# A change to a kernel

A Trainium2 kernel in raw Bass. Each change is traced through the code before it is run; then its result is given, and at the end why.

## The inputs

From the reference program:

~~~python
D_MODEL = 1024
BATCH = 1
SEQ = 512
DEPTH = 1
D_MIX = D_MODEL
D_A = D_MIX // 2
D_B = D_MIX - D_A
HEAD_DIM = 64
N_GROUPS_A = D_A // HEAD_DIM
N_GROUPS_B = D_B // HEAD_DIM
K_SHORT = 3
K_CONFORMER = 31
K_FFN = 3
D_FF = 2816
D_IN = 3 * D_A + 2 * D_B
RMS_EPS = 1e-6
LN_EPS = 1e-5
DEPTH_2 = 2
CHUNK = 64
N_MIXERS = 2
RET_HEADS = 4
RET_DK = D_MODEL // RET_HEADS
RET_DV = 2 * RET_DK
RET_QK = RET_HEADS * RET_DK
RET_VW = RET_HEADS * RET_DV
ROPE_BASE = 10000.0
ATT_HEADS = 16
ATT_DH = D_MODEL // ATT_HEADS
PAST_CHUNKS = 8
BAND_PAST = PAST_CHUNKS * CHUNK
BAND = (PAST_CHUNKS + 1) * CHUNK
MAX_REL = 256
REL_TABLE = MAX_REL + CHUNK
D_FF_2 = 4 * D_MODEL
EPS = 1e-6
_drawn_inputs = setup_inputs
def setup_inputs(seed=0):
    out = dict(first_inputs(seed))
    for name, value in second_inputs(seed + 1).items():
        if name != "x":
            out[name + "_2"] = value
    return out
def setup_inputs(seed=0):
    import zlib
    import numpy as np
    out = dict(_drawn_inputs(seed))
    spreads = {}
    factors = {'ln_b_b': 4.739,
     'ret_gn_g_2': 13.802,
     'att_rel_bias_2': 64.0,
     'mlp_norm_g_2': 4.615,
     'att_w_in_2': 3.485,
     'att_w_out_2': 3.43}
    for name, (base, spread) in spreads.items():
        noise = np.random.default_rng([zlib.crc32(name.encode()), seed]).standard_normal(out[name].shape)
        drawn = base * np.exp(spread * noise) if base else spread * noise
        out[name] = __import__('jax').numpy.asarray(drawn.astype(out[name].dtype))
    for name, factor in factors.items():
        out[name] = (out[name] * factor).astype(out[name].dtype)
    return out
~~~

## The kernel

This version passes the check below. Parts that the changes do not touch are left out, as marked.

~~~python
from contextlib import ExitStack
import concourse.bass as bass
from concourse import mybir
import numpy as np
F32 = mybir.dt.float32
F32R = mybir.dt.float32r
ALU = mybir.AluOpType
ACT = mybir.ActivationFunctionType
P = 128
SEQ = 512
D = 1024
KT = D // P
ST = SEQ // P
HALF = 128
FF = 2816
D_A = 512
TAPS = 31
PADC = TAPS // 2
UPW = SEQ + 2 * PADC
RET_HEADS = 4
ATT_HEADS = 16
MLP_CHUNKS = 4
# ... lines 23 to 27 left out
MASKED = -3.0e38
MIX_UNITS = 20
ROWS = {}
# ... lines 31 to 40 left out
FIRST_TAP = [0, 0, TENSOR_TAPS + POOL_TAPS, TENSOR_TAPS + POOL_TAPS]
MIX_IN_BLOCKS = MIX_UNITS // 2
# ... lines 43 to 49 left out
CONV_BANK = [5, 4, 5, 4]
# ... lines 51 to 54 left out
BY_KEY = [0, 640, 1024, 512]
BY_QUERY = [0, 1024, 128, 512]
PACKED = 1280
TURNED = ((4, 0, 512), (5, 512, 512), (6, 1024, 256))
# ... lines 59 to 64 stand in the diff
class Count:
    def __init__(self):
        self.n, self.turn, self.per = 0, None, 0
    def value(self, off=0):
        return self.n + off if self.turn is None else self.turn * self.per + (self.n + off)
    def beyond(self, k):
        return self.turn is not None or self.n > k
# ... lines 72 to 75 left out
        self.block, self.unit = Count(), Count()
        self.latest = None
    def made(self, sem, k=1):
        self.of[sem].n += k
        self.latest = sem
        return k
    def next(self, sem, k=1):
        self.of[sem].n += k
        return self.of[sem].value()
    def now(self, sem):
        return self.of[sem].value()
    def own(self):
        return self.latest, self.of[self.latest].value()
    def repeat(self, turns, body):
        every = [*self.of.values(), self.block, self.unit]
        before = [x.n for x in every]
        body(0)
        per = [x.n - b for x, b in zip(every, before)]
        if turns == 1:
            return
        with self.engine.Fori(1, turns) as i:
            for x, b, p in zip(every, before, per):
                x.n, x.per, x.turn = b, p, i
            body(i)
        for x, b, p in zip(every, before, per):
            assert x.n - b == p
            x.n, x.turn = b + turns * p, None
def build(nc, phases, x_in, w_in, w_out, w_gate, w_up, w_down, ret_w_in, ret_w_out, att_w_in,
# ... lines 104 to 107 left out
    with ctx:
        def sb(name, shape, dt=F32):
            return ctx.enter_context(nc.sbuf_tensor(name, shape, dt))
# ... lines 111 to 113 left out
        hh = sb("hid_hi", [P, KT, SEQ], F32R)
        hl = sb("hid_lo", [P, KT, SEQ], F32R)
        raw = sb("raw", [P, 2, 2048])
        wh = sb("w_hi", [P, 2, 2048], F32R)
# ... lines 118 to 123 stand in the diff
        kh, kl = k_parts[:, 0:2, :], k_parts[:, 2:4, :]
        av = sb("att_v", [P, ST, 512], F32R)
        pth = sb("probs_t_hi", [P, PACKED], F32R)
        ptl = sb("probs_t_lo", [P, PACKED], F32R)
        r_bc = sb("r_bc", [P, SEQ])
# ... lines 129 to 133 left out
        cols = sb("cols", [P, 64])
        with ExitStack() as early:
            work = early.enter_context(nc.sbuf_tensor("work", [P, 8448], F32))
            tap_w = early.enter_context(nc.sbuf_tensor("tap_w", [P, 4, 2, P], F32))
        sb("work_in_attention", [P, 7176])
        ko = sb("k_odd", [P, 4, SEQ], F32R)
        ps = ctx.enter_context(nc.psum_tensor("ps", [P, 8, SEQ], F32))
# ... lines 141 to 143 left out
        ms, root, rc, t4 = (cols[:, 4 * k:4 * k + 4] for k in range(4))
# ... lines 145 to 148 left out
        def part(at, *shape):
            n = int(np.prod(shape))
            v = work[:, at:at + n]
            return v if len(shape) == 1 else v.rearrange("p (a b) -> p a b", a=shape[0])
# ... lines 153 to 162 left out
        gpad, gconv, gact, hval = part(3072, 2, SEQ + 2), part(4100, 2, SEQ), part(5124, 2, SEQ), part(6148, 2, SEQ)
        cos, sin, decay = part(0, SEQ), part(512, SEQ), part(1024, RET_HEADS, SEQ)
        sg, o_sb, ptf = part(3072, 4, SEQ), part(5120, ST, SEQ), part(7168, PACKED)
# ... lines 166 to 171 stand in the diff
        def prow(name, r):
            at, n = ROWS[name]
            assert r < n if isinstance(r, int) else True
            if isinstance(r, int):
                return prm[:, at + r:at + r + 1]
            return prm[:, bass.ds(r + at, 1)]
        sems = []
        def sem(name):
            sems.append(ctx.enter_context(nc.semaphore(name)))
# ... lines 181 to 186 stand in the diff
        unit_taken = sem("unit_taken")
        x_added = sem("x_added")
        x_ready = sem("x_ready")
        hid_ready = sem("hid_ready")
        hi_made = sem("hi_made")
        curve_made = sem("curve_made")
        to_hi = sem("to_hi")
# ... lines 194 to 204 left out
        dve_step = sem("dve_step")
# ... lines 206 to 235 left out
        mix_ready = sem("mix_ready")
        turned_before_att = 4 * RET_HEADS if "ret" in phases else 0
# ... lines 238 to 244 stand in the diff
                return ("final", "final_norm_g_2", 0)
            return {"ffn": ("norm", "norm_ffn_g", 0), "ret": ("double", "mix_norm_g_2", 0),
                    "mlp0": ("norm", "mlp_norm_g_2", 0), "att": ("norm", "mix_norm_g_2", 8),
                    "mlp1": ("norm", "mlp_norm_g_2", 8)}[phases[k]]
        @block.sync
        def _(sp):
# ... lines 251 to 258 stand in the diff
                src = matrix.rearrange("(k p) f -> p k f", p=P)[:, rows, wide]
                sp.dma_start(dst, src).then_inc(w_landed[slot], c.made(w_landed[slot], 16))
                c.block.n += 1
# ... lines 262 to 264 left out
            def outs_k8(matrix, k0, nk=KT):
                for b in range(4):
                    load(matrix, k0, nk, 256 * b, 256)
            for f in phases:
# ... lines 269 to 281 left out
                    def chunk(i, tiles=8):
                        for b in range(tiles // 2):
                            load(w_gate, 0, KT, i * 1024 + 256 * b, 256)
                            load(w_up, 0, KT, i * 1024 + 256 * b, 256)
                        outs_k8(w_down, i * 8, tiles)
                    c.repeat(2, chunk)
                    chunk(2, 6)
                if f == "ret":
                    def head(h):
# ... lines 291 to 294 left out
                        for c0 in (4096, 4352):
                            load(ret_w_in, 0, KT, h * 512 + c0, 256)
# ... lines 297 to 319 stand in the diff
            sp.wait_ge(out_stored, 16 * KT)
        @block.gpsimd
        def _(pool):
            c = Counts(pool, sems)
            nc.gpsimd.memset(ones[:, :], 1.0).then_inc(ones_set, 1)
            def low_half(slot, half, signal=w_lo, tiles=slice(None)):
                cut = (slice(None), slot, tiles, slice(HALF * half, HALF * (half + 1)))
                view = [t[:, :, :].rearrange("p s (k c) -> p s k c", c=256)[cut] for t in (wl, raw, wh)]
                nc.gpsimd.tensor_tensor(view[0], view[1], view[2].bitcast(F32), ALU.subtract).then_inc(signal, c.made(signal))
# ... lines 329 to 343 left out
            def short_filter(t):
# ... lines 345 to 352 left out
                nc.gpsimd.tensor_tensor(y, y, r_bc[:, :], ALU.mult).then_inc(short_ready, c.made(short_ready))
            for signal, tiles in ((first_lo, slice(0, KT // 2)), (w_lo, slice(KT // 2, KT))):
                for half in range(2):
                    if signal is first_lo:
                        pool.wait_ge(w_hi, c.next(w_hi))
                    low_half(0, half, signal, tiles)
            for u in range(2, MIX_UNITS):
                next_half(u // 2 % 2, u % 2)
                if u in PARTS_BEHIND:
# ... lines 362 to 368 stand in the diff
        @block.tensor
        def _(pe):
            c = Counts(pe, sems)
            banks = [4]
            def product(o, a, b, first, last):
# ... lines 374 to 385 stand in the diff
                w = weights(slot, 256)
                for k in range(nk):
                    if between and k == nk // 2:
                        between()
                    a = [t[:, k, HALF * half:HALF * (half + 1)] for t in w]
                    mm = product(ps[:, c.unit.n % banks[0], :], a, [t[:, k, :] for t in rhs], k == 0, k == nk - 1)
                mm.then_inc(unit_done, c.made(unit_done))
# ... lines 393 to 399 stand in the diff
                    if ready and m == 0:
                        pe.wait_ge(ready, c.next(ready))
                    if last and (m, k) == (0, 3):
                        pe.wait_ge(*last)
                    f = half + 2 * m
                    a = [t[:, k, P * f:P * (f + 1)] for t in w]
                    bank = (2 * half if bank0 is None else bank0) + m
                    mm = product(ps[:, bank, :], a, [t[:, k0 + k, :] for t in rhs], k == 0, k == 3)
                mm.then_inc(unit_done, c.made(unit_done))
# ... lines 409 to 415 stand in the diff
                    s = 2 * half + m
                    for k in range(KT):
                        a = [t[:, k, P * s:P * (s + 1)] for t in lhs]
                        mm = product(ps[:, c.unit.n % banks[0], 256 * m:256 * (m + 1)], a, [t[:, k, :] for t in w],
                                     k == 0, k == KT - 1)
                mm.then_inc(unit_done, c.made(unit_done))
# ... lines 422 to 428 stand in the diff
                for s in (2 * half, 2 * half + 1):
                    for k in range(4):
                        a = [t[:, n // 2 * 4 + k, P * s:P * (s + 1)] for t in X]
                        mm = product(ps[:, s, :], a, [t[:, k, :] for t in w], n < 2 and k == 0, n >= 2 and k == 3)
                mm.then_inc(unit_done, c.made(unit_done))
# ... lines 434 to 469 left out
            X, H = (xh, xl), (hh, hl)
            def unit_pair(rhs, nk=KT, order=None, ready=None, fresh=False, across=False, between=None, early=None):
                order = order or list(range(nk))
                late = nk // 2
                for part in (order[:-late], order[-late:]):
                    for n in range(2):
                        if between and n and part[0] != order[0]:
                            between()
                        first = part[0] == order[0]
                        if first:
# ... lines 480 to 491 stand in the diff
                            if n == 0:
                                pe.wait_ge(ready, c.next(ready))
                            a = [t[:, k, HALF * half:HALF * (half + 1)] for t in w]
                            mm = product(ps[:, (c.unit.n + n) % banks[0], :], a, [t[:, k, :] for t in rhs],
                                         k == order[0], k == order[-1])
                        if not first:
                            mm.then_inc(unit_done, c.made(unit_done))
# ... lines 499 to 512 left out
            for f in phases:
# ... lines 514 to 545 left out
                    def chunk(i, tiles=8, first=False):
                        if first:
                            first_units(order, plain=True)
                        for _ in range(4 if first else 0, 2 * tiles):
                            unit8(X)
                        unit_pair(H, tiles, ready=hid_ready)
                        for _ in range(6):
                            unit8(H, tiles)
# ... lines 554 to 557 left out
                if f == "ret":
                    def head(h, first=False):
# ... lines 560 to 591 left out
                        for j in range(4):
                            for i in range(ST):
                                mm = nc.tensor.transpose(ps[:, 4 + j, P * i:P * (i + 1)],
                                                         o_sb[:, i, P * j:P * (j + 1)], ident[:, :])
                            mm.then_inc(turned, c.made(turned))
                        unit8(X)
                        unit4(H, 0, ready=hid_ready, fresh=2)
                        for _ in range(3):
                            unit4(H, 0)
                    head(0, True)
# ... lines 602 to 618 stand in the diff
                        slot0 = (c.unit.n - n) // 2 % 2
                        unit8(X, slot=(slot0 + n % 2) % 2, half=n // 2, ahead=(1, 2, 0, 1)[n], between=between)
                    def unit4_narrow(n):
# ... lines 622 to 718 left out
        def _(act):
# ... lines 720 to 727 left out
            def convert(n=1):
                for _ in range(n):
                    place = c.of[w_hi]
                    halves = place.n
# ... lines 732 to 741 stand in the diff
                convert()
            def make_root():
                act.wait_ge(to_curve, c.next(to_curve))
                nc.scalar.activation(root, ms, ACT.Sqrt).then_inc(curve_made, c.made(curve_made))
            def make_roots():
                act.wait_ge(to_curve, c.next(to_curve))
                nc.scalar.activation(ps[:, 5, :], ps[:, 4, :], ACT.Sqrt).then_inc(curve_made, c.made(curve_made))
# ... lines 749 to 761 stand in the diff
                if kind == "final":
                    nc.scalar.activation(x[:, d, :], x[:, d, :], ACT.Copy, scale=prow(name, row + d)).then_inc(hi_made, c.made(hi_made))
                    return
                nc.scalar.activation(x[:, d, :], x[:, d, :], ACT.Copy, scale=prow("norm_final_g", d)).then_inc(act_step, c.made(act_step))
                act.wait_ge(act_step, c.now(act_step))
                nc.scalar.activation(xh[:, d, :], x[:, d, :], ACT.Copy, scale=prow(name, row + d)).then_inc(hi_made, c.made(hi_made))
                nc.scalar.activation(square_bank(place, 1), x[:, d, :], ACT.Square).then_inc(curve_made, c.made(curve_made))
            def out_units8(prepare=None):
                for d in range(KT):
                    if d < KT - 1:
                        after_unit()
                    if prepare:
                        act.wait_ge(unit_taken, c.unit.value(0 if d < KT - 1 else 1))
                        prep(d, d, *prepare)
                after_unit()
# ... lines 777 to 801 left out
            def load_bias(h):
                for p0, n in ((0, 448), (64, SEQ)):
                    act.dma_start(bias[p0:p0 + 64, h % 4, 0:n], bias_dram[h, p0:p0 + 64, 0:n]).then_inc(bias_landed[h % 4], 16)
# ... lines 805 to 821 left out
            for f in phases:
# ... lines 823 to 895 left out
                if f == "ret":
# ... lines 897 to 938 left out
                    head(0)
                    head(1)
# ... lines 941 to 957 stand in the diff
                    chunk(MLP_CHUNKS - 1, nxt)
                if f == "att":
                    banks[0] = 2
                    make_root()
                    def qk_done(n):
                        act.wait_ge(unit_done, c.next(unit_done))
                        c.unit.n += 1
                        convert((1, 0, 2, 1)[n])
                    def qk_hi(n, later=0):
                        act.wait_ge(unit_taken, c.unit.value(-later))
# ... lines 968 to 1076 left out
        def _(dve):
# ... lines 1078 to 1080 left out
            def bank():
                return ps[:, c.unit.n % banks[0], :]
# ... lines 1083 to 1128 left out
            def factor():
                spread_factor()
                V.tensor_copy(r_bc[:, :], ps[:, 5, :]).then_inc(dve_step, c.made(dve_step))
                dve.wait_ge(dve_step, c.now(dve_step))
            def input_lo(d, name, row):
                dve.wait_ge(hi_made, c.next(hi_made))
                V.scalar_tensor_tensor(xl[:, d, :], x[:, d, :], prow(name, row + d), xh[:, d, :].bitcast(F32),
                                       ALU.mult, ALU.subtract).then_inc(x_ready, c.made(x_ready))
            def start_sums(prepare):
# ... lines 1138 to 1148 stand in the diff
                    add_squares(r_bc, 1, stats_in if last else dve_step)
                else:
                    add_squares(ssq, 0, stats_in if last else dve_step)
# ... lines 1152 to 1171 stand in the diff
                    V.tensor_tensor(x[:, d, :], x[:, d, :], bank(), ALU.add).then_inc(unit_taken, c.made(unit_taken))
                    if prepare:
                        finish_tile(NATURAL, d, prepare)
                    c.unit.n += 1
            def out_units4(prepare=None, between=None):
                for n, d in enumerate(K4_ORDER):
                    half, m = n // 2 % 2, n % 2
                    if m == 0:
                        dve.wait_ge(unit_done, c.next(unit_done))
# ... lines 1181 to 1196 left out
            def hid_lo(k, src):
                dve.wait_ge(hi_made, c.next(hi_made))
                V.tensor_tensor(hl[:, k, :], src, hh[:, k, :].bitcast(F32), ALU.subtract).then_inc(hid_ready, c.made(hid_ready))
# ... lines 1200 to 1218 left out
            for f in phases:
# ... lines 1220 to 1354 left out
                if f == "ret":
# ... lines 1356 to 1461 left out
                    def v_unit(n):
                        dve.wait_ge(unit_done, c.next(unit_done))
                        dve.wait_ge(hi_made, c.next(hi_made))
                        for s in (2 * n - 4, 2 * n - 3):
                            i = V.scalar_tensor_tensor(hl[:, 4 + s, :], ps[:, s, :], rc[:, s:s + 1], hh[:, 4 + s, :].bitcast(F32),
                                                       ALU.mult, ALU.subtract)
                            if s % 2:
                                i.then_inc(unit_taken, c.made(unit_taken, 3 if n == 2 else 1))
# ... lines 1470 to 1472 left out
                    head(0, first=True)
                    head(1)
# ... lines 1475 to 1497 stand in the diff
                    factor()
                    def value_lo():
                        dve.wait_ge(unit_done, c.next(unit_done))
                        dve.wait_ge(hi_made, c.next(hi_made))
                        half = c.unit.n % 2
# ... lines 1503 to 1630 left out
    half = D // RET_HEADS // 2
# ... lines 1632 to 1640 left out
def program(nc, a, phases=PHASES):
# ... lines 1642 to 1665 left out
~~~

## The check

Each version is built for the chip and then run in the instruction-level simulator with its race detector on. The run must end, and the outputs must be finite and agree with the reference within bounds. A version can fail by a data race, a semaphore race, a deadlock, NaN or inf, wrong values, a read of memory that it has not written, or a refusal by the build. The simulator fills memory that was never written with NaN and refuses most reads of bytes that still belong to an earlier tile.

## Change 1, to the kernel above

~~~diff
--- before.py
+++ after.py
@@ -59,6 +59,12 @@
 SCORES = {0: (2, 0), 2: (2, 128), 3: (3, 0), 1: (6, 256)}
 K4_ORDER = [0, 2, 1, 3, 4, 6, 5, 7]
 NATURAL = list(range(KT))
+QUARTERS = ("b11", "b21", "t1", "b22", "t2", "t3", "t4")
+BLOCK_KINDS = {"mix": ["raw"] * 14, "ffn": ["raw"] * 34, "ret": ["raw"] * 32, "att": ["raw"] * 16,
+               "mlp0": (["raw"] * 4 + list(QUARTERS)) * MLP_CHUNKS, "mlp1": (["raw"] * 4 + list(QUARTERS)) * MLP_CHUNKS}
+ADDED_TO = {"b11": (0, 0), "b21": (0, 0), "t1": (1, 1), "b22": (1, 0), "t2": (1, 0), "t3": (1, 1), "t4": (0, 1)}
+IN_A = ("b11", "t2", "t3", "t4")
+LAST_TILES = [4, 6, 5, 7, 0, 2, 1, 3]
 def taps_after(u):
     g = u - FIRST_TAP_UNIT
     return range(g, min(g + 1, TENSOR_TAPS)) if g >= 0 else range(0)
@@ -118,6 +124,9 @@
         wl = sb("w_lo", [P, 2, 2048], F32R)
         with ExitStack() as early:
             pieces = early.enter_context(nc.sbuf_tensor("filter_pieces", [P, 17 * SEQ], F32))
+        with ExitStack() as early:
+            combined = early.enter_context(nc.sbuf_tensor("combined", [P, 6144], F32R))
+            down_0 = early.enter_context(nc.sbuf_tensor("down_0", [P, 2048], F32))
         qh = sb("q_hi", [P, 2, SEQ], F32R)
         ql = sb("q_lo", [P, 2, SEQ], F32R)
         k_parts = sb("k_parts", [P, 4, SEQ], F32R)
@@ -166,6 +175,24 @@
         final_square = part(5124, SEQ)
         def square_bank(place, which):
             return ps[:, 4 + 2 * (place % 2) + which, :]
+        down = [down_0[:, :], part(2048, 2048), part(4096, 2048), part(0, 2048)]
+        down_of = {"b11": down[0], "b22": down[2], "b21": down[3], "t1": down[0], "t3": down[1]}
+        even_sq, a12_sq = part(7172, SEQ), part(7684, 256)
+        combined_hi, combined_lo = (combined[:, at:at + 3072].rearrange("p (n k c) -> p n k c", n=3, k=4) for at in (0, 3072))
+        in_psum = ps[:, 4:8, :]
+        def operand(kind, k):
+            if kind in ("b21", "t4"):
+                cut = slice(0, 256) if kind == "b21" else slice(256, 512)
+                return hh[:, k, cut], hl[:, k, cut]
+            if kind in ("t1", "t2"):
+                cut = slice(0, 256) if kind == "t1" else slice(256, 512)
+                return hh[:, 4 + k, cut], hl[:, 4 + k, cut]
+            n = ("b11", "t3", "b22").index(kind)
+            return combined_hi[:, n, k, :], combined_lo[:, n, k, :]
+        def halves_of(block, half):
+            return block.rearrange("p (k c) -> p k c", c=256)[:, :, HALF * half:HALF * (half + 1)]
+        def psum_half(half):
+            return in_psum.rearrange("p b (k c) -> p (b k) c", c=256)[:, :, HALF * half:HALF * (half + 1)]
         bias, probs, mixed = part(0, 4, SEQ), part(2048, 2, PACKED), [part(4608, SEQ), part(5124, SEQ)]
         def av_part(s, which):
             return av[:, s, :].rearrange("p (h c d) -> p h c d", h=4, c=2)[:, :, which, :]
@@ -181,6 +208,21 @@
             return sems[-1]
         w_landed = [sem(f"w_landed{i}") for i in range(2)]
         bias_landed = [sem(f"bias_landed{i}") for i in range(4)]
+        down_landed = [sem(f"down_landed{i}") for i in range(4)]
+        t1_made = sem("t1_made")
+        t1_copied = sem("t1_copied")
+        t2_made = sem("t2_made")
+        t3_made = sem("t3_made")
+        t_lo = sem("t_lo")
+        even_made = sem("even_made")
+        s3_made = sem("s3_made")
+        s3_hi = sem("s3_hi")
+        odd_made = sem("odd_made")
+        s_made = sem("s_made")
+        s_hi = sem("s_hi")
+        a11_ready = sem("a11_ready")
+        a12_ready = sem("a12_ready")
+        s_ready = sem("s_ready")
         w_hi = sem("w_hi")
         w_lo = sem("w_lo")
         unit_done = sem("unit_done")
@@ -238,7 +280,17 @@
         pt_before_att = ST * RET_HEADS if "ret" in phases else 0
         qk_before_att = 2 * RET_HEADS if "ret" in phases else 0
         block = ctx.enter_context(nc.Block())
-        n_blocks = sum({"mix": 14, "ffn": 34, "ret": 32, "mlp0": 32, "att": 16, "mlp1": 32}[f] for f in phases)
+        plan = [kind for f in phases for kind in BLOCK_KINDS[f]]
+        n_blocks = len(plan)
+        raw_blocks = [b for b in range(n_blocks) if plan[b] == "raw"]
+        lows = [0]
+        for kind in plan:
+            for _ in range(2):
+                lows.append(lows[-1] + (kind not in ("t2", "t4")))
+        def turn_of(b):
+            return plan[:b].count(plan[b])
+        def begins(f):
+            return sum(len(BLOCK_KINDS[g]) for g in phases[:phases.index(f)])
         def next_prep(f):
             k = phases.index(f) + 1
             if k == len(phases):
@@ -251,8 +303,10 @@
             c = Counts(sp, sems)
             def load(matrix, k0, nk, c0, width):
                 slot = c.block.n % 2
-                if c.block.beyond(1):
+                if c.block.turn is not None:
                     sp.wait_ge(w_lo, 2 * c.block.value(-1))
+                elif c.block.n > 1:
+                    sp.wait_ge(w_lo, lows[2 * raw_blocks[c.block.n - 2] + 2])
                 dst = raw[:, slot, 0:nk * width].rearrange("p (k c) -> p k c", k=nk)
                 rows = slice(k0, k0 + nk) if isinstance(k0, int) else bass.ds(k0, nk)
                 wide = slice(c0, c0 + width) if isinstance(c0, int) else bass.ds(c0, width)
@@ -297,23 +351,42 @@
                         outs_k4(ret_w_out, h * 4)
                     c.repeat(RET_HEADS, head)
                 if f == "att":
-                    def group(g):
+                    for g in range(4):
                         for c0 in (0, 1024, 2048):
                             load(att_w_in, 0, KT, g * 256 + c0, 256)
-                    def group_pair(gp):
-                        group(gp * 2)
-                        group(gp * 2 + 1)
-                    c.repeat(2, group_pair)
                     outs_k4(att_w_out, 0)
                     outs_k4(att_w_out, 4)
                 if f in ("mlp0", "mlp1"):
                     m = int(f[-1])
-                    def chunk(i, m=m):
+                    def load_quarter(i, q, rows, cols, turn):
+                        src = w2[m].rearrange("(k p) f -> p k f", p=P)
+                        sp.dma_start(down[q].rearrange("p (k c) -> p k c", k=4),
+                                     src[:, i * 8 + rows:i * 8 + 8:2, 512 * cols:512 * (cols + 1)]).then_inc(down_landed[q], 16)
+                    def load_quarters(i):
+                        turn = MLP_CHUNKS * m + i
+                        here = begins(f) + 11 * (i - 1)
+                        if i == 0:
+                            sp.wait_ge(unit_done, 2 * begins(f))
+                        else:
+                            sp.wait_ge(w_lo, lows[2 * (here + 4 + QUARTERS.index("t1")) + 2])
+                            sp.wait_ge(t1_copied, turn)
+                        load_quarter(i, 0, 0, 0, turn)
+                        if i:
+                            sp.wait_ge(t2_made, 4 * turn)
+                        load_quarter(i, 3, 1, 0, turn)
+                        if i:
+                            sp.wait_ge(t3_made, 2 * turn)
+                            sp.wait_ge(w_lo, lows[2 * (here + 4 + QUARTERS.index("t3")) + 2])
+                        load_quarter(i, 1, 0, 1, turn)
+                        load_quarter(i, 2, 1, 1, turn)
+                    for i in range(MLP_CHUNKS):
                         for b in range(4):
+                            if i and b == 2:
+                                load_quarters(i)
                             load(w1[m], 0, KT, i * 1024 + 256 * b, 256)
-                        outs_k8(w2[m], i * 8)
-                    c.repeat(MLP_CHUNKS, chunk)
-            assert c.block.n == n_blocks
+                        if i == 0:
+                            load_quarters(0)
+            assert c.block.n == len(raw_blocks)
             for ready, n in enumerate(OUT_BY_SP):
                 sp.wait_ge(out_ready, ready + 1)
                 sp.dma_start(out[P * n:P * (n + 1), :], x[:, n, :]).then_inc(out_stored, 16)
@@ -362,7 +435,28 @@
                     long_part(*PARTS_BEHIND[u])
                 if u in SHORT_BEHIND:
                     short_filter(SHORT_BEHIND[u])
-            c.repeat((n_blocks - MIX_IN_BLOCKS) // 2, pair)
+            plain = (plan + ["b11"]).index("b11") - 4
+            c.repeat((plain - MIX_IN_BLOCKS) // 2, pair)
+            for b in range(plain, n_blocks):
+                kind = plan[b]
+                for half in range(2):
+                    c.next(w_hi)
+                    if kind in ("t2", "t4"):
+                        continue
+                    pool.wait_ge(w_hi, 2 * b + half + 1)
+                    source = raw[:, raw_blocks.index(b) % 2, :] if kind == "raw" else down_of[kind]
+                    nc.gpsimd.tensor_tensor(halves_of(wl[:, b % 2, :], half), halves_of(source, half),
+                                            halves_of(wh[:, b % 2, :], half).bitcast(F32), ALU.subtract).then_inc(
+                        w_lo, c.made(w_lo))
+                if kind == "b11":
+                    pool.wait_ge(w_lo, lows[2 * b + 2])
+                    pool.wait_ge(down_landed[1], 16 * (turn_of(b) + 1))
+                    for cut in (slice(0, 1024), slice(1024, 2048)):
+                        nc.gpsimd.tensor_tensor(down[0][:, cut], down[1][:, cut], down[0][:, cut], ALU.subtract).then_inc(t1_made, 1)
+                if kind == "b22":
+                    pool.wait_ge(t1_made, 2 * (turn_of(b) + 1))
+                    for cut in (slice(0, 1024), slice(1024, 2048)):
+                        nc.gpsimd.tensor_tensor(down[1][:, cut], down[2][:, cut], down[1][:, cut], ALU.subtract).then_inc(t3_made, 1)
             pool.wait_ge(r_copied, 1)
             for n in OUT_BY_POOL:
                 nc.gpsimd.tensor_tensor(x[:, n, :], x[:, n, :], r_bc[:, :], ALU.mult).then_inc(pool_ready, 1)
@@ -374,12 +468,15 @@
                 nc.tensor.matmul(o, a[0], b[0], start=first, stop=False, skip_group_check=True)
                 nc.tensor.matmul(o, a[0], b[1], start=False, stop=False, skip_group_check=True)
                 return nc.tensor.matmul(o, a[1], b[0], start=False, stop=last, skip_group_check=True)
+            def low(ahead):
+                n = c.unit.value(ahead)
+                return lows[n] if isinstance(n, int) else n
             def weights(slot, width):
                 return [t[:, slot, :].rearrange("p (k c) -> p k c", c=width) for t in (wh, wl)]
             def unit8(rhs, nk=KT, fresh=None, slot=None, half=None, ahead=1, between=None):
                 slot = c.unit.n // 2 % 2 if slot is None else slot
                 half = c.unit.n % 2 if half is None else half
-                pe.wait_ge(w_lo, c.unit.value(ahead))
+                pe.wait_ge(w_lo, low(ahead))
                 others = banks[0] - 1 if fresh is None else fresh
                 if c.unit.beyond(others):
                     pe.wait_ge(unit_taken, c.unit.value(-others))
@@ -393,7 +490,7 @@
                 c.unit.n += 1
             def unit4(rhs, k0, ready=None, fresh=1, bank0=None, last=None):
                 slot, half = c.unit.n // 2 % 2, c.unit.n % 2
-                pe.wait_ge(w_lo, c.unit.value(1))
+                pe.wait_ge(w_lo, low(1))
                 pe.wait_ge(unit_taken, c.unit.value(-fresh))
                 w = weights(slot, 512)
                 for m, k in [(m, k) for tiles in ((0, 1, 2), (3,)) for m in range(2) for k in tiles]:
@@ -409,7 +506,7 @@
                 c.unit.n += 1
             def unit_v(lhs):
                 slot, half = c.unit.n // 2 % 2, c.unit.n % 2
-                pe.wait_ge(w_lo, c.unit.value(2 - half))
+                pe.wait_ge(w_lo, low(2 - half))
                 pe.wait_ge(unit_taken, c.unit.value(1 - banks[0]))
                 w = weights(slot, 256)
                 for m in range(2):
@@ -422,7 +519,7 @@
                 c.unit.n += 1
             def unit_value(n):
                 slot, half = c.unit.n // 2 % 2, c.unit.n % 2
-                pe.wait_ge(w_lo, c.unit.value(2 - half))
+                pe.wait_ge(w_lo, low(2 - half))
                 if n < 2:
                     pe.wait_ge(unit_taken, c.unit.value(n - 2))
                 w = weights(slot, 512)
@@ -480,12 +577,12 @@
                             if early:
                                 pe.wait_ge(early, n + 1)
                             else:
-                                pe.wait_ge(w_lo, c.unit.value(1 + (2 * n if across else n)))
+                                pe.wait_ge(w_lo, low(1 + (2 * n if across else n)))
                             others = 1 if fresh else banks[0] - 1 - n
                             if c.unit.beyond(others):
                                 pe.wait_ge(unit_taken, c.unit.value(-others))
                         elif early:
-                            pe.wait_ge(w_lo, c.unit.value(1 + n))
+                            pe.wait_ge(w_lo, low(1 + n))
                         slot, half = (c.unit.n // 2 + n) % 2 if across else c.unit.n // 2 % 2, 0 if across else n
                         w = weights(slot, 256)
                         for k in part:
@@ -602,17 +699,41 @@
                     c.repeat(RET_HEADS - 1, head)
                     order = K4_ORDER
                 if f in ("mlp0", "mlp1"):
+                    def quarter(kind, turn, half, banks_of):
+                        if kind in ("t2", "t4"):
+                            pe.wait_ge(t_lo, 4 * turn + (1 if kind == "t2" else 3) + half)
+                        else:
+                            pe.wait_ge(w_lo, low(1))
+                        back = {"b11": 4, "b21": 4, "t2": 8}.get(kind, 2)
+                        pe.wait_ge(unit_taken, c.unit.value(1 - back))
+                        w = weights(c.unit.n // 2 % 2, 512)
+                        bank = banks_of["a" if kind in IN_A else "c"][half]
+                        opens, ends = kind in ("b11", "b21", "t1"), kind in ("b21", "b22", "t4")
+                        ready = {"b11": a11_ready, "b21": a12_ready, "t4": a12_ready}.get(kind, s_ready)
+                        for m in range(2):
+                            for k in range(4):
+                                if half == 0 and m == 0:
+                                    pe.wait_ge(ready, 4 * turn + k + 1)
+                                d = P * (half + 2 * m)
+                                mm = product(ps[:, bank, 256 * m:256 * (m + 1)], [t[:, k, d:d + P] for t in w], operand(kind, k),
+                                             opens and m == 0 and k == 0, ends and k == 3)
+                        mm.then_inc(unit_done, c.made(unit_done))
+                        c.unit.n += 1
                     def chunk(i, first=False):
+                        turn = MLP_CHUNKS * int(f[-1]) + i
                         if first:
                             first_units(order, plain=True)
                         for _ in range(4 if first else 0, 8):
                             unit8(X)
-                        unit_pair(H, ready=hid_ready)
-                        for _ in range(6):
-                            unit8(H)
+                        n = c.unit.n
+                        banks_of = {"a": (n % 4, (n + 1) % 4), "c": ((n + 2) % 4, (n + 3) % 4)}
+                        for kind in QUARTERS:
+                            for half in range(2):
+                                quarter(kind, turn, half, banks_of)
                     chunk(0, True)
-                    c.repeat(MLP_CHUNKS - 1, chunk)
-                    order = NATURAL
+                    for i in range(1, MLP_CHUNKS):
+                        chunk(i)
+                    order = LAST_TILES
                 if f == "att":
                     banks[0] = 2
                     def qk_unit(n, between=None):
@@ -732,10 +853,26 @@
                     if place.turn is None and halves >= 2 * n_blocks:
                         return
                     slot, half = halves // 2 % 2, halves % 2
-                    act.wait_ge(w_landed[slot], place.value(-(halves % 4)) * 4 + 16)
-                    cut = (slice(None), slot, slice(None), slice(HALF * half, HALF * (half + 1)))
-                    view = [t[:, :, :].rearrange("p s (k c) -> p s k c", c=256)[cut] for t in (wh, raw)]
-                    nc.scalar.activation(view[0], view[1], ACT.Copy).then_inc(w_hi, c.made(w_hi))
+                    kind = "raw" if place.turn is not None else plan[halves // 2]
+                    if kind == "raw":
+                        r = raw_blocks.index(halves // 2) if place.turn is None else None
+                        at = place.value(-(halves % 4)) * 4 + 16 if r is None else 16 * (r // 2 + 1)
+                        act.wait_ge(w_landed[slot if r is None else r % 2], at)
+                        source = halves_of(raw[:, slot if r is None else r % 2, :], half)
+                    else:
+                        turn = turn_of(halves // 2)
+                        source = psum_half(half) if kind in ("t2", "t4") else halves_of(down_of[kind], half)
+                    if kind in ("b11", "b21", "b22"):
+                        act.wait_ge(down_landed[{"b11": 0, "b21": 3, "b22": 2}[kind]], 16 * (turn + 1))
+                    if kind == "t1":
+                        act.wait_ge(t1_made, 2 * (turn + 1))
+                    if kind == "t3":
+                        act.wait_ge(t3_made, 2 * (turn + 1))
+                    if kind in ("t2", "t4"):
+                        act.wait_ge(t2_made, 4 * turn + (2 if kind == "t2" else 4))
+                        if half:
+                            act.wait_ge(t_lo, 4 * turn + (1 if kind == "t2" else 3))
+                    nc.scalar.activation(halves_of(wh[:, slot, :], half), source, ACT.Copy).then_inc(w_hi, c.made(w_hi))
             def after_unit():
                 act.wait_ge(unit_done, c.next(unit_done))
                 c.unit.n += 1
@@ -749,13 +886,13 @@
             def hi_of(dst, src):
                 act.wait_ge(to_hi, c.next(to_hi))
                 nc.scalar.activation(dst, src, ACT.Copy).then_inc(hi_made, c.made(hi_made))
-            def prep(d, place, kind, name, row):
+            def prep(d, place, kind, name, row, bank=None):
                 if kind == "norm":
                     nc.scalar.activation(xh[:, d, :], x[:, d, :], ACT.Copy, scale=prow(name, row + d)).then_inc(hi_made, c.made(hi_made))
                 last = kind == "final" and place == KT - 1
                 signal = last_square if last else curve_made
-                nc.scalar.activation(final_square if last else square_bank(place, 0), x[:, d, :], ACT.Square).then_inc(
-                    signal, c.made(signal))
+                nc.scalar.activation(final_square if last else square_bank(place, 0) if bank is None else ps[:, bank, :],
+                                     x[:, d, :], ACT.Square).then_inc(signal, c.made(signal))
                 if kind == "norm":
                     return
                 act.wait_ge(signal, c.now(signal))
@@ -941,17 +1078,52 @@
                     head(2)
                     head(3, nxt)
                 if f in ("mlp0", "mlp1"):
+                    def even_tile(j):
+                        act.wait_ge(unit_taken, c.unit.value(0))
+                        nc.scalar.activation(ps[:, 4, 0:256], hval[:, 0, 0:256], ACT.Square)
+                        nc.scalar.activation(even_sq, hval[:, 0, :], ACT.Square)
+                        nc.scalar.activation(combined_hi[:, 0, j, :], hval[:, 0, 0:256], ACT.Square).then_inc(even_made, c.made(even_made))
+                        act.wait_ge(s3_made, c.next(s3_made))
+                        nc.scalar.activation(combined_hi[:, 1, j, :], ps[:, 4, 256:512], ACT.Copy).then_inc(s3_hi, c.made(s3_hi))
+                    def odd_tile(j):
+                        act.wait_ge(unit_taken, c.unit.value(0))
+                        nc.scalar.activation(ps[:, 5, :], hval[:, 1, :], ACT.Square)
+                        nc.scalar.activation(a12_sq, hval[:, 1, 0:256], ACT.Square)
+                        nc.scalar.activation(hh[:, j, :], hval[:, 1, :], ACT.Square).then_inc(odd_made, c.made(odd_made))
+                        act.wait_ge(s_made, c.next(s_made))
+                        nc.scalar.activation(hh[:, 4 + j, :], ps[:, 6, :], ACT.Copy)
+                        nc.scalar.activation(combined_hi[:, 2, j, :], ps[:, 7, 0:256], ACT.Copy).then_inc(s_hi, c.made(s_hi))
+                    def chunk(i, prepare=None, first=False):
+                        turn = MLP_CHUNKS * int(f[-1]) + i
+                        for u in range(8):
+                            if first and u < 2:
+                                if u == 0:
+                                    after_unit()
+                                    after_unit()
+                                    c.unit.n -= 1
+                                else:
+                                    c.unit.n += 1
+                            else:
+                                after_unit()
+                            (odd_tile if u % 2 else even_tile)(u // 2)
+                        for u in range(14):
+                            after_unit()
+                            if u == 1:
+                                act.wait_ge(s_ready, 4 * (turn + 1))
+                                nc.scalar.activation(in_psum, down[0].rearrange("p (b c) -> p b c", c=SEQ), ACT.Copy).then_inc(
+                                    t1_copied, c.made(t1_copied))
+                            if prepare and f == "mlp0" and "att" in phases and u in (7, 8):
+                                act.wait_ge(t2_made, 4 * (turn + 1))
+                                act.wait_ge(w_lo, lows[c.unit.n])
+                                for h in (2 * (u - 7), 2 * (u - 7) + 1):
+                                    load_bias(h)
+                            if prepare and u >= 10:
+                                act.wait_ge(unit_taken, c.unit.value(0))
+                                for n in (2 * (u - 10), 2 * (u - 10) + 1):
+                                    prep(LAST_TILES[n], n, *prepare, bank=4 + n % 4)
+                    make_roots()
                     if f == "mlp0" and "att" in phases:
                         act.wait_ge(bias_spread, 16 * BIAS_PIECES)
-                        for h in range(4):
-                            load_bias(h)
-                    def chunk(i, prepare=None, first=False):
-                        for u in range(8):
-                            for _ in range((2, 0, 1, 1, 1, 1, 1, 1)[u] if first else 1):
-                                after_unit()
-                            hi_of(hh[:, u, :], hval[:, u % 2, :])
-                        out_units8(prepare)
-                    make_roots()
                     chunk(0, first=True)
                     chunk(1)
                     chunk(2)
@@ -1138,11 +1310,12 @@
                 if prepare[0] == "double":
                     V.memset(r_bc[:, :], 0.0).then_inc(dve_step, c.made(dve_step))
                 V.memset(ssq[:, :], 0.0).then_inc(dve_step, c.made(dve_step))
-            def sum_squares(place, prepare, last):
+            def sum_squares(place, prepare, last, four=False):
                 def add_squares(total, which, signal):
                     dve.wait_ge(curve_made, c.next(curve_made))
                     dve.wait_ge(*c.own())
-                    V.tensor_tensor(total[:, :], total[:, :], square_bank(place, which), ALU.add).then_inc(
+                    square = ps[:, 4 + place % 4, :] if four else square_bank(place, which)
+                    V.tensor_tensor(total[:, :], total[:, :], square, ALU.add).then_inc(
                         signal, c.made(signal))
                 if prepare[0] == "double":
                     add_squares(ssq, 0, dve_step)
@@ -1152,20 +1325,20 @@
             def next_lo(d, prepare):
                 if prepare[0] != "final":
                     input_lo(d, *prepare[1:])
-            def finish_tile(order, n, prepare):
+            def finish_tile(order, n, prepare, four=False):
                 final = prepare[0] == "final"
                 if n == 0:
                     start_sums(prepare)
                 elif n < KT - 1:
-                    sum_squares(n - 1, prepare, False)
+                    sum_squares(n - 1, prepare, False, four)
                     next_lo(order[n - 1], prepare)
                 elif final:
-                    sum_squares(n - 1, prepare, True)
+                    sum_squares(n - 1, prepare, True, four)
                 else:
                     next_lo(order[n - 1], prepare)
                     next_lo(order[n], prepare)
-                    sum_squares(n - 1, prepare, False)
-                    sum_squares(n, prepare, True)
+                    sum_squares(n - 1, prepare, False, four)
+                    sum_squares(n, prepare, True, four)
             def out_units8(prepare=None):
                 for d in range(KT):
                     dve.wait_ge(unit_done, c.next(unit_done))
@@ -1475,23 +1648,89 @@
                     head(2)
                     head(3, nxt)
                 if f in ("mlp0", "mlp1"):
-                    if f == "mlp0" and "att" in phases:
-                        V.memset(bias[0:64, :, 448:512], MASKED).then_inc(dve_step, c.made(dve_step))
+                    def relu(u):
+                        dve.wait_ge(unit_done, c.next(unit_done))
+                        V.scalar_tensor_tensor(hval[:, u % 2, :], bank(), 0.0, r_bc[:, :], ALU.max, ALU.mult).then_inc(
+                            unit_taken, c.made(unit_taken))
+                        c.unit.n += 1
+                    def even_lo(j):
+                        dve.wait_ge(even_made, c.next(even_made))
+                        V.tensor_tensor(combined_lo[:, 0, j, :], ps[:, 4, 0:256], combined_hi[:, 0, j, :].bitcast(F32),
+                                        ALU.subtract).then_inc(a11_ready, c.made(a11_ready))
+                        V.tensor_tensor(ps[:, 4, 256:512], ps[:, 4, 0:256], even_sq[:, 256:512], ALU.subtract).then_inc(
+                            s3_made, c.made(s3_made))
+                    def odd_lo(j):
+                        dve.wait_ge(s3_hi, c.next(s3_hi))
+                        V.tensor_tensor(combined_lo[:, 1, j, :], ps[:, 4, 256:512], combined_hi[:, 1, j, :].bitcast(F32),
+                                        ALU.subtract).then_inc(dve_step, c.made(dve_step))
+                        dve.wait_ge(odd_made, c.next(odd_made))
+                        V.tensor_tensor(hl[:, j, :], ps[:, 5, :], hh[:, j, :].bitcast(F32), ALU.subtract).then_inc(
+                            a12_ready, c.made(a12_ready))
+                        V.tensor_tensor(ps[:, 6, 0:256], ps[:, 5, 256:512], even_sq[:, 256:512], ALU.add).then_inc(
+                            dve_step, c.made(dve_step))
+                        dve.wait_ge(dve_step, c.now(dve_step))
+                        V.tensor_tensor(ps[:, 6, 256:512], ps[:, 6, 0:256], even_sq[:, 0:256], ALU.subtract).then_inc(
+                            dve_step, c.made(dve_step))
+                        dve.wait_ge(dve_step, c.now(dve_step))
+                        V.tensor_tensor(ps[:, 7, 0:256], a12_sq, ps[:, 6, 256:512], ALU.subtract).then_inc(
+                            s_made, c.made(s_made))
+                    def sums_lo(j):
+                        dve.wait_ge(s_hi, c.next(s_hi))
+                        V.tensor_tensor(hl[:, 4 + j, :], ps[:, 6, :], hh[:, 4 + j, :].bitcast(F32), ALU.subtract).then_inc(
+                            dve_step, c.made(dve_step))
+                        V.tensor_tensor(combined_lo[:, 2, j, :], ps[:, 7, 0:256], combined_hi[:, 2, j, :].bitcast(F32),
+                                        ALU.subtract).then_inc(s_ready, c.made(s_ready))
+                    def from_psum(source):
+                        for at in range(0, 4, 2):
+                            V.tensor_tensor(ps[:, 4 + at:6 + at, :], source[:, SEQ * at:SEQ * (at + 2)].rearrange("p (b c) -> p b c", b=2),
+                                            ps[:, 4 + at:6 + at, :], ALU.subtract).then_inc(t2_made, c.made(t2_made))
+                    def psum_lo(b, half):
+                        dve.wait_ge(w_hi, 2 * b + half + 1)
+                        V.tensor_tensor(halves_of(wl[:, b % 2, :], half), psum_half(half),
+                                        halves_of(wh[:, b % 2, :], half).bitcast(F32), ALU.subtract).then_inc(t_lo, c.made(t_lo))
                     def chunk(i, prepare=None):
                         for u in range(8):
+                            relu(u)
+                            if u % 2:
+                                odd_lo(u // 2)
+                            else:
+                                if u:
+                                    sums_lo(u // 2 - 1)
+                                even_lo(u // 2)
+                        sums_lo(3)
+                        n0 = c.unit.n
+                        block = n0 // 2
+                        for u in range(14):
+                            kind, half = QUARTERS[u // 2], u % 2
+                            where = (n0 + half + (0 if kind in IN_A else 2)) % 4
+                            cols, rows = ADDED_TO[kind]
+                            d = 4 * rows + half
                             dve.wait_ge(unit_done, c.next(unit_done))
-                            h = hval[:, u % 2, :]
-                            dve.wait_ge(*c.own())
-                            V.scalar_tensor_tensor(h, bank(), 0.0, r_bc[:, :], ALU.max, ALU.mult).then_inc(unit_taken, c.made(unit_taken))
-                            dve.wait_ge(unit_taken, c.now(unit_taken))
+                            tiles = x[:, d:d + 3:2, 256 * cols:256 * (cols + 1)]
+                            V.tensor_tensor(tiles, tiles, ps[:, where, :].rearrange("p (m c) -> p m c", m=2), ALU.add).then_inc(
+                                unit_taken, c.made(unit_taken))
                             c.unit.n += 1
-                            V.tensor_tensor(h, h, h, ALU.mult).then_inc(to_hi, c.made(to_hi))
-                            if u:
-                                hid_lo(u - 1, hval[:, (u - 1) % 2, :])
-                        hid_lo(KT - 1, hval[:, 1, :])
-                        out_units8(prepare)
+                            if u == 2:
+                                dve.wait_ge(t1_copied, c.next(t1_copied))
+                                dve.wait_ge(down_landed[2], 16 * (MLP_CHUNKS * int(f[-1]) + i + 1))
+                                from_psum(down[2])
+                            if u in (4, 5):
+                                psum_lo(block + 4, half)
+                            if u == 5:
+                                dve.wait_ge(down_landed[3], 16 * (MLP_CHUNKS * int(f[-1]) + i + 1))
+                                from_psum(down[3])
+                                if prepare and f == "mlp0" and "att" in phases:
+                                    dve.wait_ge(w_lo, lows[2 * (block + 1) + 2])
+                                    dve.wait_ge(t2_made, c.now(t2_made))
+                                    V.memset(bias[0:64, :, 448:512], MASKED).then_inc(dve_step, c.made(dve_step))
+                            if u in (8, 9):
+                                psum_lo(block + 6, half)
+                            if prepare and u >= 10:
+                                for n in (2 * (u - 10), 2 * (u - 10) + 1):
+                                    finish_tile(LAST_TILES, n, prepare, True)
                     factor_rows()
-                    c.repeat(MLP_CHUNKS - 1, chunk)
+                    for i in range(MLP_CHUNKS - 1):
+                        chunk(i)
                     chunk(MLP_CHUNKS - 1, nxt)
                 if f == "att":
                     banks[0] = 2
~~~

### Trace

1. The hunks, in order.
 - Constants: `QUARTERS`, `BLOCK_KINDS`, `ADDED_TO`, `IN_A`, `LAST_TILES`.
 - SBUF: `combined` (6144 floats) and `down_0` (2048) laid in released space; `down[1..3]`, `even_sq`, `a12_sq` as parts of `work`; `in_psum` is banks 4 to 7.
 - Semaphores: `down_landed`, `t1_made`, `t1_copied`, `t2_made`, `t3_made`, `t_lo` and the tile signals.
 - Block plan: `plan`, `raw_blocks`, `lows`.
 - SP: raw loads wait by `lows`; four quarter loads per chunk; att loop unrolled.
 - Pool: explicit block loop, builds T1 and T3.
 - PE: `low(...)`, `quarter`, `order = LAST_TILES`.
 - ACT: `convert` by kind, `prep` with a bank, even/odd tiles, PSUM copy, bias loads moved.
 - DVE: sums, `from_psum`, `psum_lo`, additions to `x`, last tiles.

2. Do the aliases fit? After the release, `qh`, `ql`, `k_parts`, `av` take 0..6144 floats and `pth`, `ptl` take 6144..8704. `combined` covers 0..6144 and `down_0` 6144..8192, so `r_bc` at 8704 is untouched. In `work`, `down[3]` is 0..2048, `down[1]` 2048..4096, `down[2]` 4096..6144, `hval` 6148..7172, `even_sq` ..7684, `a12_sq` ..7940, below 8448. These are disjoint.

3. Can a quarter land on live data? For i=0, `sp.wait_ge(unit_done, 2 * begins(f))` follows the previous phase's last product. For i=1, `down[0]` waits for T1's low halves and `t1_copied` 1. `down[3]` waits for `t2_made` 4, with b21's low half earlier on Pool. `down[1]` and `down[2]` wait for `t3_made` 2 and T3's lows. Every printed reader is covered.

4. Could SP's order starve ACT? In chunk 1, raw blocks 2 and 3 sit behind `load_quarters(1)`. Its last wait is for T3 of chunk 0, converted after u=6 and 7 of chunk 0, which need no raw block of chunk 1. The cycle does not form.

5. Do wh and wl slots match? Mlp0 begins at block 14+34+32=80. `convert` fills half n+4 after unit n, so slot `halves // 2 % 2` was read by a finished unit. Pool skips t2 and t4; `lows` does too, and PE waits on `t_lo` there. T2 half 0 is converted after u=4: `t2_made` 4*turn+2 comes from DVE after u=2, and DVE's `psum_lo` at u=4 follows the ACT write. Half 1 waits `t_lo` 4*turn+1. T4 has the same shape at u=8 and 9. It advances.

6. PSUM banks. First b11 unit n=2*84=168: bank a is (0,1), c is (2,3). b11 waits `unit_taken` n-3; b21 half 0 at n+2 waits n-1; t1 at n+4 waits n+3, the taking of b21 half 0; t2 at n+8 waits n+1; t3 at n+10 waits n+9; t4 at n+12 waits n+11. No unit starts in a bank that DVE still reads. The Trainium skill's PSUM page says an opening matmul clears the written bits of the whole bank in its quadrants. `opens and m == 0 and k == 0` opens the bank once in each opening unit, so m=1 overwrites its clear columns, and the later kinds that do not open add.

7. Banks 4 to 7. ACT's `in_psum` copy waits `s_ready` 4*(turn+1), DVE's last read of the sums. `prep` at u=10 waits `unit_taken` n0+11, after `psum_lo` at u=9. Place 4 reuses bank 4 at u=12, after `sum_squares(0)` in DVE's u=10. Ordered.

8. Is the algebra right? Let A be sequence by hidden, B hidden by output.
 - `load_quarter(i, q, rows, cols)`: `down[0]`=B11 (even hidden tiles, low outputs), `down[1]`=B12, `down[3]`=B21, `down[2]`=B22.
 - Pool: T1=B12-B11, T3=B22-B12. DVE: T2=B22-T1, then T4=B21-T2.
 - Operands: b11 A11, b21 A12, t1 S1=A21+A22, t2 S2=S1-A11, t3 S3=A11-A21, b22 S4=A12-S2, t4 A22.
 - Bank a runs A11B11, +S2T2, +S3T3, +A22T4. Bank c: A12B21; then S1T1, +S4B22.
 This is the seven-product scheme. C12 (first 256 positions, output tiles 4 to 7) needs the sums after b22 and t2. C21 (last 256 positions, tiles 0 to 3) needs the sum after t4.

9. Where do they go? DVE has `cols, rows = ADDED_TO[kind]`, `d = 4 * rows + half`, and `x[:, d:d + 3:2, 256 * cols:256 * (cols + 1)]`. Is the middle axis of `x` the output dimension? `prow(name, row + d)` and `out[P * n:P * (n + 1), :]` with `x[:, n, :]` say yes, and the last axis is sequence.
 - b11, b21 are (0,0): correct. t1, t3 are (1,1): correct.
 - b22 and t2 are (1,0): cols=1, rows=0, so tiles 0 to 3, positions 256..511. They belong in tiles 4 to 7, positions 0..255.
 - t4 is (0,1): cols=0, rows=1, so tiles 4 to 7, positions 0..255. It belongs in tiles 0 to 3, positions 256..511.
 Could the scheme be transposed throughout? No: t4 pairs the slice 256..512 of `hh[:, k]` with B21 of the low outputs, yet is added to low positions and high outputs. The table reads as (output half, sequence half) and is unpacked the other way.

10. A second witness is `LAST_TILES = [4, 6, 5, 7, 0, 2, 1, 3]`. It preps tile 4 at u=10, right after t3 half 0. At u=12 the code writes tiles 4 and 6 once more, so their squares and `xh` are stale as well.

11. Does that late write race with ACT? Before u=12 DVE has consumed `curve_made` for places 0 to 2 (tiles 4, 6, 5); before u=13, places 3 and 4, so tile 7 too. For the norm case, ACT's reads of each rewritten tile are over. No unordered access is shown there.

12. Two of four quadrants of every MLP output receive each other's result, from chunk 0 of mlp0 through all eight chunks. The values remain finite. Hidden lines such as `first_units` are left out. The waits traced close, so the forecast is a run that ends with values far from the reference. A race at the rewritten tiles is the lesser possibility.

Verdict before the run: it gives wrong values (chance of passing: 3 in 100).

### Result

The version failed with a data race.

~~~text
RaceCondition: Single-core race (core 0)
READ(x) without proper synchronization with prior op WRITE(x) which is DVE instruction #783, but this READ is only synchronized with DVE instructions through #780.
Prior Instruction I-15646 : DVE TensorTensor wait:S[unit_done]>=169 out=[dt.float32@x_set:[[4096, 128], [1024, 2], [1, 256]]] in=[dt.float32@x_set:[[4096, 128], [1024, 2], [1, 256]], dt.float32@ps_set:[[4096, 128], [1, 512]]] op=AluOpType.add  update:S[unit_taken]++1
Current Instruction I-15650 : DVE TensorTensor wait:S[unit_done]>=171 out=[dt.float32@x_set:[[4096, 128], [1024, 2], [1, 256]]] in=[dt.float32@x_set:[[4096, 128], [1024, 2], [1, 256]], dt.float32@ps_set+1024:[[4096, 128], [1, 512]]] op=AluOpType.add  update:S[unit_taken]++1
~~~

## Trying a fix

Both instructions are DVE additions to `x`. With b11's first unit at 168, `unit_done` 169 marks u=0 (b11) and 171 marks u=2 (b21), in banks 0 and 2. Both map to (0, 0) with half 0, so u=2 reads tiles 0 and 2, positions 0..255, which #783 wrote; DVE is known finished only through #780. PE's b21 waits `unit_taken` 167, too early to cover u=0. Change 1 made several quarters add to the same tiles without a wait on the earlier addition; b22/t2 and t1/t3 repeat this. A wait on DVE's current `unit_taken` before every addition orders them all, across chunks too. Separately, step 9's exchanged unpacking of `ADDED_TO` misplaces b22, t2 and t4; reading rows first corrects it and makes `LAST_TILES` follow completion.

~~~diff
--- before.py
+++ after.py
@@ -1704,7 +1704,8 @@
                             kind, half = QUARTERS[u // 2], u % 2
                             where = (n0 + half + (0 if kind in IN_A else 2)) % 4
-                            cols, rows = ADDED_TO[kind]
+                            rows, cols = ADDED_TO[kind]
                             d = 4 * rows + half
                             dve.wait_ge(unit_done, c.next(unit_done))
+                            dve.wait_ge(unit_taken, c.now(unit_taken))
                             tiles = x[:, d:d + 3:2, 256 * cols:256 * (cols + 1)]
                             V.tensor_tensor(tiles, tiles, ps[:, where, :].rearrange("p (m c) -> p m c", m=2), ALU.add).then_inc(
~~~

The wait asks only for increments of earlier DVE instructions, so it can neither starve nor miss an earlier addition to `x`. With rows first, b22 and t2 reach tiles 4 to 7 at low positions and t4 reaches tiles 0 to 3 at high positions, and no prepared tile is written again. No count changes. The remaining risk is a later fault hidden by the early stop, in the attention phase or the final output, whose lines are partly left out. Chance of passing: 77 in 100.

The patched version failed with a data race.

~~~text
RaceCondition: Single-core race (core 0)
WRITE(ps) without proper synchronization with prior op READ(ps) which is DVE instruction #792, but this WRITE is only synchronized with DVE instructions through #790.
Prior Instruction I-15670 : DVE TensorTensor wait:S[w_hi]>=178 out=[dt.float32r@w_lo_set+128:[[4096, 128], [256, 8], [1, 128]]] in=[dt.float32@ps_set+2176:[[4096, 128], [256, 8], [1, 128]], dt.float32@w_hi_set+128:[[4096, 128], [256, 8], [1, 128]]] op=AluOpType.subtract  update:S[t_lo]++1
Current Instruction I-15672 : DVE TensorTensor wait:S[down_landed3]>=16 out=[dt.float32@ps_set+2048:[[4096, 128], [1, 1024]]] in=[dt.float32@work_set:[[8448, 128], [1, 1024]], dt.float32@ps_set+2048:[[4096, 128], [1, 1024]]] op=AluOpType.subtract  update:S[t2_made]++1
~~~

### A second try, on top of the first

The first fault is gone: the additions to `x` pass, and a fault it hid now shows. The prior instruction, #792, is `psum_lo(block + 4, 1)` at u=5: it waits `w_hi` 2*88+1+1 = 178, reads banks 4 to 7 and signals `t_lo`. The current one is the first half of `from_psum(down[3])`, which waits `down_landed3` 16 and overwrites banks 4 and 5 in place. Neither `w_hi` nor the DMA count shows that #792 has finished; DVE is covered only through #790. Change 1 put the T4 subtraction directly behind the T2 low half. DVE has to wait on its own `t_lo` first, which covers both halves of the subtraction. At u=2 `t1_copied`, behind `s_ready`, already covers the earlier reads; after T4's low parts, `unit_taken` and ACT's waits order the next writers.

~~~diff
--- before.py
+++ after.py
@@ -1720,4 +1720,5 @@
                             if u == 5:
                                 dve.wait_ge(down_landed[3], 16 * (MLP_CHUNKS * int(f[-1]) + i + 1))
+                                dve.wait_ge(t_lo, c.now(t_lo))
                                 from_psum(down[3])
                                 if prepare and f == "mlp0" and "att" in phases:
~~~

Only DVE raises `t_lo`, and at u=5 its count is 4*turn+2, already issued, so the wait must end and must cover both low halves of T2. No other engine's count moves. Same-engine reuse elsewhere in the printed chunk, on ACT and Pool too, passes through another engine or an own wait. What remains is a hidden fault at the last tiles, in attention, or in the final output, partly in left-out lines. Chance of passing: 78 in 100.

The patched version passed the check.

The pass confirms the ordering waits with the corrected unpacking as a whole; the table hunk was not tested alone, and the patched version was not run on a chip. The first try named t1/t3 with b22/t2, and that is false for t1/t3: PE waits for `unit_taken` n+9 before t3 half 0, which covers t1's adds, counted by n+6. For b22/t2 it is true: before t2 half 0, PE has waited only for n+6, and b22 half 0's add makes n+7. The `unit_taken` wait orders more than the tiles need: it waits for the add just before, although adds to the same words are at least two units apart. By the count `c.unit.value(-1)` would suffice there. The seven-product scheme stays whole.

## Why change 1 failed

The checker does not take queue order on DVE as synchronization: there a read after an earlier write, and a write after an earlier read, both need a wait or an explicit drain that proves the earlier instruction complete. That rule comes from the two messages. A wait on `unit_done` shows DVE's own progress only as far as PE had itself waited for it, directly or through others.

Before the change, `out_units8` added each tile once per chunk, so the waits of the units between covered the earlier add. Banks 4 to 7 had no in-place rewrite behind `psum_lo`, which the change brought in.

On a chip, the Trainium skill's VectorE page says a same-engine read after write can be stale, but that one intervening DVE op removed this in measurement. The add of unit 169 always intervenes, so for the first pair the checker alone likely objects. This is an inference.

The trace in hindsight. No step visited DVE against itself on `x`. Step 6 recounted `unit_taken` as PE's bank guard, and step 11 tested the tiles against ACT only. Step 9 even noted "b11, b21 are (0,0)", the same words two units apart. The removed code held the hint: `dve.wait_ge(*c.own())` and `dve.wait_ge(unit_taken, c.now(unit_taken))` stood between dependent DVE operations.

Step 7 went from the `in_psum` copy to `prep` and passed over u=5, where `psum_lo` is followed by `from_psum(down[3])`. The second run stopped there.

The swapped table of step 9 is a genuine further fault by the algebra. The patched version reads `rows, cols = ADDED_TO[kind]`, which also makes `LAST_TILES` consistent. No run reached its wrong values, so the forecast of step 12 was not tested. Its "The waits traced close" was false, and the race it kept as a lesser possibility was at the rewritten tiles, not between b11 and b21, where the first run stopped.

To carry over. When a raw kernel starts adding several partial results into the same SBUF words, or rewrites a buffer in place, check each access against the earlier ones to the same bytes on the same engine, wherever at least one of the two writes, and work out whether a wait that the engine makes between them, directly or through another engine, proves the earlier one complete. A wait on another engine's semaphore proves that engine's counted work and, of the waiting engine's own work, only what the other engine had itself waited for, directly or through others.
